# A change to a kernel

A Trainium2 kernel in raw Bass. Each change is traced through the code before it is run; then its result is given, and at the end why.

## The inputs

From the reference program:

~~~python
D_MODEL = 1024
BATCH = 1
SEQ = 512
DEPTH = 2
DEC_BATCH = 8
DEC_SEQ = 16
PAST_LEN = 256
CHUNK = 64
D_PLE = 256
D_FF = 2816
N_EVEN = (DEPTH + 1) // 2
N_ODD = DEPTH // 2
H_A = 4
DK_A = 128
DV_A = 128
CONV_A = 4
QKV_A = H_A * (2 * DK_A + DV_A)
H_B = 4
DK_B = 128
DV_B = 128
CONV_C = 3
MIX_EVEN = H_A * DV_A + H_B * DV_B
EPS = 1e-6
kernel_name = "hybrid_gdn_mlstm_shortconv_stream_step"
_drawn_inputs = setup_inputs
def setup_inputs(seed: int = 0) -> dict:
    key = jax.random.key(seed)
    ks = jax.random.split(key, 32)
    nrm = lambda k, s, sc: jax.random.normal(k, s, jnp.float32) * sc
    dt = jnp.exp(jax.random.uniform(ks[20], (N_EVEN, H_A), jnp.float32, np.log(1e-3), np.log(1e-1)))
    return {
        "x_prompt": nrm(ks[0], (BATCH, SEQ, D_MODEL), 1.0),
        "x_sample": nrm(ks[1], (DEC_BATCH, DEC_SEQ, D_MODEL), 1.0),
        "state_gdn_conv": nrm(ks[2], (N_EVEN, DEC_BATCH, CONV_A - 1, QKV_A), 1.0),
        "state_gdn_S": nrm(ks[3], (N_EVEN, DEC_BATCH, H_A, DK_A, DV_A), 0.1),
        "state_mlstm_C": nrm(ks[4], (N_EVEN, DEC_BATCH, H_B, DK_B, DV_B), 0.1),
        "state_mlstm_n": nrm(ks[5], (N_EVEN, DEC_BATCH, H_B, DK_B), 0.1),
        "state_mlstm_m": nrm(ks[6], (N_EVEN, DEC_BATCH, H_B), 1.0),
        "state_conv": nrm(ks[7], (N_ODD, DEC_BATCH, CONV_C - 1, D_MODEL), 1.0),
        "p_prompt": nrm(ks[8], (DEPTH, BATCH, SEQ, D_PLE), 1.0),
        "p_sample": nrm(ks[9], (DEPTH, DEC_BATCH, DEC_SEQ, D_PLE), 1.0),
        "norm_g": 1.0 + nrm(ks[10], (DEPTH, 4, D_MODEL), 0.02),
        "final_norm": 1.0 + nrm(ks[11], (D_MODEL,), 0.02),
        "ffn_w_gu": nrm(ks[12], (DEPTH, 2, D_MODEL, 2 * D_FF), D_MODEL ** -0.5),
        "ffn_w_d": nrm(ks[13], (DEPTH, 2, D_FF, D_MODEL), D_FF ** -0.5),
        "w_ple": nrm(ks[14], (DEPTH, D_PLE, D_MODEL), D_PLE ** -0.5),
        "w_ple_gate": nrm(ks[15], (DEPTH, D_MODEL, D_MODEL), D_MODEL ** -0.5),
        "w_in_even": nrm(ks[16], (N_EVEN, D_MODEL, sum(_even_split_sizes())), D_MODEL ** -0.5),
        "gdn_conv_w": nrm(ks[17], (N_EVEN, CONV_A, QKV_A), CONV_A ** -0.5),
        "gdn_a_log": jnp.log(jax.random.uniform(ks[18], (N_EVEN, H_A), jnp.float32, 1.0, 16.0)),
        "gdn_dt_bias": dt + jnp.log(-jnp.expm1(-dt)),
        "gdn_norm_w": 1.0 + nrm(ks[19], (N_EVEN, DV_A), 0.02),
        "mlstm_b_i": nrm(ks[21], (N_EVEN, H_B), 0.1),
        "mlstm_b_f": jnp.linspace(3.0, 6.0, H_B, dtype=jnp.float32)[None, :] + nrm(ks[22], (N_EVEN, H_B), 0.1),
        "mlstm_norm_w": 1.0 + nrm(ks[23], (N_EVEN, H_B * DV_B), 0.02),
        "w_out_even": nrm(ks[24], (N_EVEN, MIX_EVEN, D_MODEL), MIX_EVEN ** -0.5),
        "w_in_odd": nrm(ks[25], (N_ODD, D_MODEL, 3 * D_MODEL), D_MODEL ** -0.5),
        "conv_c_w": nrm(ks[26], (N_ODD, CONV_C, D_MODEL), CONV_C ** -0.5),
        "w_out_odd": nrm(ks[27], (N_ODD, D_MODEL, D_MODEL), D_MODEL ** -0.5),
    }
def setup_inputs(seed=0):
    import zlib
    import numpy as np
    out = dict(_drawn_inputs(seed))
    spreads = {}
    factors = {'final_norm': 2.824, 'gdn_norm_w': 6.08, 'mlstm_b_i': 4.322, 'mlstm_norm_w': 6.622}
    for name, (base, spread) in spreads.items():
        noise = np.random.default_rng([zlib.crc32(name.encode()), seed]).standard_normal(out[name].shape)
        drawn = base * np.exp(spread * noise) if base else spread * noise
        out[name] = __import__('jax').numpy.asarray(drawn.astype(out[name].dtype))
    for name, factor in factors.items():
        out[name] = (out[name] * factor).astype(out[name].dtype)
    return out
~~~

## The kernel

This version passes the check below. Parts that the changes do not touch are left out, as marked.

~~~python
import concourse.bass as bass
from concourse import mybir
from contextlib import ExitStack
def stream_step(nc, ins, outs):
    fp32 = mybir.dt.float32
    fp32r = mybir.dt.float32r
    ALU = mybir.AluOpType
    ACT = mybir.ActivationFunctionType
    P = 128
    BATCH, SEQ, D = ins["x_prompt"].shape
    DECB, DECT, _ = ins["x_sample"].shape
    DEPTH = ins["norm_g"].shape[0]
    DFF = ins["ffn_w_d"].shape[2]
    DPLE = ins["w_ple"].shape[1]
    HA, DK = ins["state_gdn_S"].shape[2:4]
    HB = ins["state_mlstm_C"].shape[2]
    assert BATCH == 1 and DECB * DECT == P and SEQ % P == 0 and HA == HB == 4 and DK == P
    T = SEQ + P
    HT = T // 2
    NTILE = T // P
# ... lines 21 to 25 left out
    KA, KC = ins["gdn_conv_w"].shape[1], ins["conv_c_w"].shape[1]
    EPS = 1e-6
    NA = 3 * HA
    LVL = 7
    LVLS = 4
    MW = P + 1
    ctx = ExitStack()
    with ctx:
# ... lines 34 to 38 left out
        def sb(name, shape, dt=fp32):
            size = 4
            for s in shape[1:]:
                size *= s
            place[0] = -(-place[0] // 32) * 32
            t = at(name, shape, place[0], dt)
            place[0] += size
            assert place[0] <= 229344, (name, place[0])
            return t
        def sem(name):
            return ctx.enter_context(nc.semaphore(name))
# ... lines 50 to 75 left out
        sg = at("sg", [P, HA, DECB, P], place[0] - 4 * HB * DECB * MW)
# ... lines 77 to 89 left out
        VS8 = at("VS8", [P, 8, HA * P], XH0)
        spread_c = at("spread_c", [P, DECB, P], XH0 + 8 * 4 * HA * P)
        stc = at("stc", [P, HB, DECB, MW], XL0)
# ... lines 93 to 97 left out
        W9 = sb("W9", [P, 9, HA * MW])
# ... lines 99 to 115 left out
        R1 = sb("R1", [P, T])
        nout = at("nout", [P, (HB + 1) * P], place[0] - PIECE)
        R0 = place[0]
        R2 = sb("R2", [P, T])
# ... lines 120 to 122 left out
        ccstate = sb("ccstate", [P, KD, DECB * CC])
        cccoll = at("cccoll", [P, KD, CC + DECB * CC], R0)
        ident = sb("ident", [P, P])
# ... lines 126 to 131 stand in the diff
        vec2 = sb("vec2", [P, NV2])
        vneg = sb("vneg", [P, NV1])
        one = sb("one", [P, 1])
        eps = sb("eps", [P, 1])
        wg = sb("wg", [P, KD, 16])
        gcol = sb("gcol", [P, 8])
        GC = 64 + HA - 32
        gcols = sb("gcols", [P, GC])
        kcol = sb("kcol", [P, 8])
        small = sb("small", [4, 8])
        m0 = sb("m0", [4, DECB])
        mfin = sb("mfin", [4, 1 + DECB])
        NSEG = SEQ // P + DECB
        minr = sb("minr", [4, NSEG])
        ps = [ctx.enter_context(nc.psum_tensor(f"ps{i}", [P, 2, 512], fp32)) for i in range(4)]
        dt_, ig_, fg_, hf_ = rtmp
        sq_, hi_, ct_ = (qkv[:, 2 * NA - 4 + i, :] for i in range(3))
        def halves(tok):
            return tok.rearrange("p (a b) -> p a b", a=2)
        def bank(i):
# ... lines 152 to 163 stand in the diff
            return VS8[:, i, :].rearrange("p (h t) -> p h t", h=HA)
        def z_at(q, c):
            if q < 2:
# ... lines 167 to 181 left out
        def W(i):
            return W9[:, i, 0:HA * P].rearrange("p (h t) -> p h t", h=HA)
# ... lines 184 to 215 left out
        dve_own = sem("dve_own")
# ... lines 217 to 236 left out
        z_out = sem("z_out")
# ... lines 238 to 246 left out
        o_gated = sem("o_gated")
        o_high = sem("o_high")
# ... lines 249 to 259 stand in the diff
        m_final = sem("m_final")
        y_in = sem("y_in")
# ... lines 262 to 279 left out
        core = {k: sem("core_" + k) for k in (
            "bcast",
            "prod", "expin", "c0", "x0", "xt0",
            "gam", "eg",
            "kk", "np", "tr", "ktr",
            "kend", "ctl", "x6", "xr",
# ... lines 286 to 295 left out
        ms_pe, ms_act, ms_dve = sem("ms_pe"), sem("ms_act"), sem("ms_dve")
        MS_PE = "gates qin qk floor kend vt kt den nsum".split()
        MS_ACT = "gates qin floor kend vt kt den".split()
        MS_DVE = "gates qk q nq kend n out".split()
# ... lines 300 to 414 left out
        def ple_stage(i):
# ... lines 416 to 425 left out
            for what, o in s["order"]:
# ... lines 427 to 429 left out
                ends = i == DEPTH - 1 and o >= KD - 2
# ... lines 431 to 473 left out
        core_stage = next(s for s in stages if s["kind"] == "core")
# ... lines 475 to 564 left out
        def _(sp):
# ... lines 566 to 606 left out
            for s in stages:
# ... lines 608 to 613 left out
                elif s["kind"] in ("down", "ple", "odd_in", "even_in"):
                    count = {"down": KD, "ple": 2 * KD, "odd_in": 3 * KD, "even_in": 2 * NA + 1}[s["kind"]]
                    for n in range(max(ahead, s["n0"]), s["n0"] + count):
# ... lines 617 to 621 left out
                        if "p_layer" in s and n == s["n0"] + 3:
                            sp.wait_ge(prod_done, 7 * len([p for p in units[:units.index(("block", n))] if p[0] == "pair"]))
                            i = s["p_layer"]
                            sp.dma_start(pstage[:, 0:NTILE - 1, :], ins["p_prompt"][i, 0].rearrange("(t p) d -> p t d", p=P)).then_inc(p_loaded, 16)
                            sp.dma_start(pstage[:, NTILE - 1, :], ins["p_sample"][i].rearrange("b t d -> (b t) d")).then_inc(p_loaded, 16)
# ... lines 627 to 634 left out
                elif s["kind"] == "core":
                    z0 = s["z0"]
# ... lines 637 to 644 left out
                    sp.wait_ge(job_done, done_at(block_job[z0 + 7]))
                    for h in range(HB):
                        sp.dma_start(stc[:, h, :, 0:P], ins["state_mlstm_C"][0, :, h].rearrange("b k v -> k b v")).then_inc(c_loaded, 16)
                        with nc.allow_non_contiguous_dma(reason="normalisers as a column"):
                            sp.dma_start(stc[:, h, :, P:MW], ins["state_mlstm_n"][0, :, h].rearrange("b (k o) -> k b o", o=1)).then_inc(c_loaded, 16)
                    sp.wait_ge(ml_dve, len(ML_DVE) * (NTILE - 1))
                    for h in range(HA):
                        sp.dma_start(sg[:, h], ins["state_gdn_S"][0, :, h].rearrange("b k v -> k b v")).then_inc(states_loaded, 16)
# ... lines 653 to 655 left out
                    sp.wait_ge(core["up"], NTILE - 1)
                    sp.dma_start(outs["gdn_S_p"][0, 0].rearrange("h k v -> k h v"), pS[:]).then_inc(out_stored, 16)
                    sp.dma_start(outs["mlstm_C_p"][0, 0].rearrange("h k v -> k h v"), pC[:, :, 0:P]).then_inc(out_stored, 16)
                    for h in range(HA):
                        sp.wait_ge(s_added, h + 1)
                        sp.dma_start(outs["gdn_S_s"][0, :, h].rearrange("b k v -> k b v"), sg[:, h]).then_inc(out_stored, 16)
                        sp.wait_ge(c_added, h + 1)
                        sp.dma_start(outs["mlstm_C_s"][0, :, h].rearrange("b k v -> k b v"), stc[:, h, :, 0:P]).then_inc(out_stored, 16)
# ... lines 664 to 673 left out
            sp.wait_ge(out_stored, (2 + 2 + 2 + HA + HB + 2 + 2 + NTILE) * 16)
        @block.gpsimd
        def _(pool):
            own = [0]
            def step(ins_):
                own[0] += 1
                ins_.then_inc(pool_own, 1)
                pool.wait_ge(pool_own, own[0])
            def select(out, pattern, base_, mult, op):
                step(pool.affine_select(out=out, in_=out, compare_op=op, fill=0.0, base=base_, pattern=pattern,
                                        channel_multiplier=mult))
            step(pool.memset(ident[:], 0.0))
            step(pool.affine_select(out=ident[:], in_=ident[:], compare_op=ALU.not_equal, fill=1.0, base=0,
                                    pattern=[[-1, P]], channel_multiplier=1))
            step(pool.memset(one[:], 1.0))
            pool.sem_inc(ident_ready, 1)
            step(pool.memset(R1[:], 0.0))
            step(pool.memset(incl[:], 1.0))
            for g in range(2):
                select(incl[:, g, :], [[1, P]], 0, -1, ALU.is_ge)
            select(incl[:, 1, :], [[-DECT, DECB], [0, DECT]], 0, 1, ALU.is_ge)
# ... lines 695 to 700 stand in the diff
                    w = 1 << l
                    v = level[:, l, :]
                    if P // (2 * w) > 1:
                        select(v, [[-2 * w, P // (2 * w)], [0, 2 * w]], 0, 1, ALU.is_ge)
                    select(v, [[2 * w, P // (2 * w)], [0, 2 * w]], w - 1, -1, ALU.is_ge)
                    step(pool.memset(v.rearrange("p (b w) -> p b w", w=2 * w)[:, :, 0:w], 0.0))
                pool.sem_inc(pool_consts, 1)
            def low(n, kt):
                slot = raw_pos["block", n]
# ... lines 710 to 721 stand in the diff
                    quadh = ring(whi, n).rearrange("p k (q c) -> p k q c", q=4)[:, :, :, 0:4].bitcast(fp32)
                    pool.tensor_tensor(quad, wg[:].rearrange("p k (q c) -> p k q c", q=4), quadh,
# ... lines 724 to 729 left out
        def _(pe):
# ... lines 731 to 873 left out
            def z_fill(s, filled, count):
                xh_, xl_ = s["side"]
                for at_ in range(filled[0], filled[0] + count):
# ... lines 877 to 880 left out
                    if m == 0:
                        if c == 0:
                            pe.wait_ge(lo_ready, n + 1)
                        if half % 4 != 2 and half:
                            pe.wait_ge(z_out, half - (half % 4 == 3))
# ... lines 886 to 891 left out
            def delta_tile(s, filled, t):
# ... lines 893 to 936 left out
                per_head(3, lambda h: pS[:, h], lambda h: W(0)[:, h]).then_inc(core["ks"], 1)
                z_fill(s, filled, 7)
                pe.wait_ge(core["rT"], t + 1)
                pe.wait_ge(z_out, 4 * t + 3)
# ... lines 941 to 947 left out
                pe.wait_ge(core["utok"], t + 1)
# ... lines 949 to 953 left out
            def o_sums(first):
                pe.wait_ge(o_squared, first + HA)
                steps = [(q, c, piece) for q in range(first, first + HA) for c in range(2) for piece in norm_chunks(q, c)]
                for i, (q, c, (off, w, row)) in enumerate(steps):
                    last = pe.matmul(bank(1 - first // HA)[0:6 * HA, 0:w], pick[:, 6 * HA - 1 - row:12 * HA - 1 - row],
                                     o_squares(q)[:, c, off:off + w], start=(i == 0), stop=(i == len(steps) - 1), skip_group_check=True)
                last.then_inc(o_summed, 1)
            def o_spread(q):
                out = ps[3] if q < HA else ps[1 + q % 2]
                pe.wait_ge(o_inverse, 1 + q // HA)
                if q == 0:
                    pe.wait_ge(ms_dve, MS_DVE.index("out") + 1)
# ... lines 966 to 972 stand in the diff
                    for off, w, row in norm_chunks(q, c):
                        last = pe.matmul(out[:, c, off:off + w], ident[0:6 * HA, row:row + 1].to_broadcast([6 * HA, P]), rrow[:, q // HA, 0:w],
                                         start=True, stop=True)
                last.then_inc(o_broad, 1)
            def sample_tile():
                t, w = NTILE - 1, DECT
# ... lines 979 to 983 left out
                pe.wait_ge(z_out, 4 * t)
# ... lines 985 to 1022 left out
                last.then_inc(core["ks"], 1)
# ... lines 1024 to 1036 left out
                pe.wait_ge(core["utok"], t + 1)
                per_head(0, lambda h: W(1)[:, h], lambda h: W(5)[:, h]).then_inc(core["o"], 1)
                state_c(0)
# ... lines 1040 to 1059 stand in the diff
                pe.wait_ge(o_used, HA)
                for k in range(HA):
                    o_spread(HA + k)
                    if k == 0:
                        pe.wait_ge(ms_dve, MS_DVE.index("n") + 1)
                        pe.wait_ge(o_root, 2)
                        pe.transpose(bank(0)[0:HB, P:2 * P], pC[:, :, P], ident[:])
                        for h in range(HB):
                            last = pe.transpose(bank(1)[0:DECB, h * P:(h + 1) * P], stc[:, h, :, P], ident[:])
                        last.then_inc(n_moved, 1)
                    mm(n, hi, lo, first=hidden, part=(k, k + 1))
                pe.wait_ge(states_done, 2)
                mm(n + 1, hi, lo, part=(0, HA))
                mm(n, hi, lo, first=hidden, part=(HA, KD))
# ... lines 1074 to 1097 stand in the diff
                q = qkv[:, 8:8 + HB, tile(NTILE - 1)]
                hs = h * P
                if h == 0:
                    pe.wait_ge(ms_act, MS_ACT.index("vt") + 1)
                    pe.wait_ge(ms_dve, MS_DVE.index("q") + 1)
                pe.matmul(bank(7)[:, hs:hs + P], VS(5)[:, h], VS(3)[:, h], start=True, stop=False)
                for b in range(DECB):
                    last = pe.matmul(bank(7)[:, hs + b * w:hs + (b + 1) * w], stc[:, h, b, 0:P], q[:, h, b * w:(b + 1) * w],
                                     start=False, stop=(b == DECB - 1))
                last.then_inc(num_done, 1)
            def sample_part(part):
                t = NTILE - 1
# ... lines 1110 to 1114 left out
                elif part in ("qin", "floor", "kend"):
                    if part == "qin":
                        pe.wait_ge(gcol_kept, 1)
                    else:
                        pe.wait_ge(ms_act, MS_ACT.index("qin" if part == "floor" else "floor") + 1)
                    last = spread(7, R2, {"qin": 32, "floor": 64, "kend": 96}[part], t)
                elif part == "qk":
                    pe.wait_ge(ms_dve, MS_DVE.index("gates") + 1)
                    last = per_head(6, lambda h: k[:, h], lambda h: q[:, h])
                elif part == "vt":
                    pe.wait_ge(ms_dve, MS_DVE.index("qk") + 1)
                    for h in range(HB):
                        last = pe.transpose(bank(6)[:, h * P:(h + 1) * P], v[:, h], ident[:])
                elif part == "kt":
                    pe.wait_ge(ms_dve, MS_DVE.index("kend") + 1)
                    for h in range(HB):
                        last = pe.transpose(bank(6)[:, h * P:(h + 1) * P], VS(4)[:, h], ident[:])
                elif part == "den":
                    pe.wait_ge(ms_act, MS_ACT.index("kt") + 1)
                    pe.wait_ge(ms_dve, MS_DVE.index("nq") + 1)
                    for h in range(HB):
                        hs = h * P
# ... lines 1137 to 1145 stand in the diff
                def state_update(b, h0):
                    for h in (h0, h0 + 1):
                        last = pe.matmul(bank(b)[:, (h - h0) * MW:(h - h0 + 1) * MW], V(6)[:, h], V8[:, 5, h * MW:(h + 1) * MW],
# ... lines 1149 to 1306 left out
        def _(act):
# ... lines 1308 to 1447 left out
            for s in stages:
# ... lines 1449 to 1581 left out
                elif kind == "even_in":
# ... lines 1583 to 1600 left out
                    for a, b_, c, bias, sgn in rows_:
                        own(act.activation(b_, a, ACT.Abs, bias=bias, scale=sgn).then_inc(act_own, 1), act_own)
                    for a, b_, c, bias, sgn in rows_:
                        own(act.activation(b_, b_, ACT.Exp, scale=-1.0).then_inc(act_own, 1), act_own)
                    prep_next(n + NA + 2, 2)
                    for a, b_, c, bias, sgn in rows_:
                        own(act.activation(b_, b_, ACT.Ln, bias=1.0).then_inc(act_own, 1), act_own)
                        own(act.activation(c, a, ACT.Relu, bias=bias, scale=sgn).then_inc(row_act, 1), row_act)
# ... lines 1609 to 1618 left out
                elif kind == "core":
                    z0 = s["z0"]
                    def z_copy(half):
# ... lines 1622 to 1627 left out
                        act.copy(z_at(Z_ORDER[i], c), bank([5, 5, 4, 5][half % 4])[:, 0:HT].rearrange("p (i j) -> p i j", i=4)).then_inc(z_out, 1)
                        if c:
                            act.sem_inc(slot_free[j % 4], 1)
                    for t in range(NTILE - 1):
# ... lines 1632 to 1639 left out
                        for l in range(1, L):
# ... lines 1641 to 1646 left out
                            if l == 4 and t:
                                prep(z0 + [4, 6, 8][t - 1])
                        z_copy(4 * t + 2)
                        act.wait_ge(core["rt"], t + 1)
                        act.copy(W(8), heads(4)).then_inc(core["rtok"], 1)
                        act.wait_ge(core["u"], t + 1)
                        act.copy(W(1), heads(3)).then_inc(core["utok"], 1)
# ... lines 1654 to 1669 stand in the diff
                        if first:
                            act.wait_ge(o_summed, 1)
                        for q in range(first, first + HA):
                            act.activation(o_squares(q), halves(qkv[:, 16 + q, :]), ACT.Square).then_inc(o_squared, 1)
                    def o_roots(first):
                        act.wait_ge(o_summed, 1 + first // HA)
                        act.activation(rrow[:, first // HA], bank(1 - first // HA)[0:6 * HA, 0:P], ACT.Sqrt, scale=1.0 / P,
# ... lines 1677 to 1679 left out
                    for h in range(HA):
                        own(act.activation(W(1)[:, h], heads(1)[:, h], ACT.Relu, scale=-1.0, bias=gcols[:, h:h + 1]).then_inc(act_own, 1), act_own)
                    act.activation(W(1), W(1), ACT.Exp, scale=-1.0).then_inc(core["gam"], 1)
# ... lines 1683 to 1688 left out
                    act.wait_ge(ms_dve, MS_DVE.index("gates") + 1)
                    act.activation(VS(0), VS(0), ACT.Exp).then_inc(ms_act, 1)
                    act.wait_ge(ms_pe, MS_PE.index("qin") + 1)
                    act.activation(VS(1), heads(7), ACT.Exp).then_inc(ms_act, 1)
                    for q in range(2 * HA):
                        if q % HA == 0:
                            act.wait_ge(z_scaled, 4 * (NTILE - 1) if q else 10)
                        act.activation(z_both(q), z_both(q), ACT.Silu if q < HA else ACT.Sigmoid).then_inc(z_act, 1)
                    act.wait_ge(ms_pe, MS_PE.index("floor") + 1)
                    act.activation(VS(2), heads(7), ACT.Exp).then_inc(ms_act, 1)
                    act.wait_ge(core["rt"], t + 1)
                    act.copy(W(8), heads(4)).then_inc(core["rtok"], 1)
                    act.wait_ge(ms_pe, MS_PE.index("kend") + 1)
                    act.activation(VS(4), heads(7), ACT.Exp).then_inc(ms_act, 1)
# ... lines 1703 to 1726 stand in the diff
                        act.copy(hh[:, q, :], qkv[:, 16 + q, :]).then_inc(o_high, 1)
                    for q in range(HA):
# ... lines 1729 to 1778 left out
        def _(dve):
# ... lines 1780 to 1782 left out
            def mul(out, a, b):
                o1(dve.tensor_tensor(out, a, b, ALU.mult))
# ... lines 1785 to 1794 left out
            def sums_13(p):
# ... lines 1796 to 1799 left out
                dve.tensor_tensor(wsum[:, 1:3], up[:, :, 0], up[:, 0, 1].unsqueeze(1).to_broadcast([P, 2, KH, P]),
                                  ALU.add).then_inc(dve_own, 1)
                own.counts[dve_own.name] = own.counts.get(dve_own.name, 0) + 1
                return own.counts[dve_own.name]
            def sums_2(p, after):
                dve.wait_ge(dve_own, after)
                dve.tensor_tensor(wsum[:, 0], wsum[:, 1], quarter(p, 2), ALU.add).then_inc(sums_ready, 1)
            def sums_4(p):
                dve.wait_ge(sums_ready, 2 * p + 1)
                dve.tensor_tensor(quarter(p, 1), wsum[:, 0], quarter(p, 3), ALU.add).then_inc(sums_ready, 1)
# ... lines 1810 to 1846 left out
            def square_sum(p, j):
                dve.wait_ge(sq_ready, 8 * p + j + 1)
                src = [qcopy, stt][j % 2][:]
                sm = sumsq_done if j == KD - 1 else dve_own
# ... lines 1851 to 1858 left out
            def tail(s):
# ... lines 1860 to 1875 left out
                def add_square(unit, o, part):
                    c = cols(part)
                    sm = tail_sum if o == KD - 1 else dve_own
# ... lines 1879 to 1890 left out
                def scale(t):
# ... lines 1892 to 1933 left out
            def delta_head(t):
# ... lines 1935 to 1938 left out
                for h in range(HA):
                    sm = core["expin"] if h == HA - 1 else dve_own
# ... lines 1941 to 1993 left out
            def keep_state(t, decay):
                dve.wait_ge(core["o"], t + 1)
                for h in range(HA):
                    sm = core["up"] if h == HA - 1 else dve_own
                    own(dve.scalar_tensor_tensor(pS[:, h], pS[:, h], decay[:, h:h + 1], heads(3)[:, h], ALU.mult, ALU.add).then_inc(sm, 1), sm)
            def sample_tile():
# ... lines 2000 to 2003 left out
                scale = float(DK) ** -0.5
                L = LVLS
                li, l2 = (LVL - 1) * t, (LVL - 2) * t
                def ms(ins_):
                    own(ins_.then_inc(ms_dve, 1), ms_dve)
# ... lines 2009 to 2037 left out
                dve.wait_ge(ms_pe, MS_PE.index("gates") + 1)
                dve.wait_ge(job_done, done_at(block_job[core_stage["z0"] + 7]))
# ... lines 2040 to 2051 left out
                dve.wait_ge(ms_act, MS_ACT.index("gates") + 1)
                mul(VS(0), VS(0), incl[:, 1, :].unsqueeze(1).to_broadcast([P, HB, P]))
                dve.wait_ge(ms_pe, MS_PE.index("qk") + 1)
                ms(dve.scalar_tensor_tensor(VS(3), heads(6), scale, VS(0), ALU.mult, ALU.mult))
                dve.wait_ge(ms_act, MS_ACT.index("qin") + 1)
# ... lines 2057 to 2060 left out
                for h in range(HB):
                    ins_ = dve.tensor_tensor(VS(7)[:, h].rearrange("p (b t) -> p b t", t=DECT), bq[:, h].rearrange("p (b t) -> p b t", t=DECT),
                                             stc[:, h, :, P:MW].to_broadcast([P, DECB, DECT]), ALU.mult)
                    (ms if h == HB - 1 else o1)(ins_)
                dve.wait_ge(core["ks"], t + 1)
                o1(dve.memset(pick, 0.0))
                o1(dve.memset(pick[:, 6 * HA - 1:6 * HA], 1.0))
                for h in range(HA):
                    sm = core["rT"] if h == HA - 1 else dve_own
                    own(dve.tensor_tensor(W(6)[:, h], v[:, h], state_products(h)[:, 1], ALU.subtract).then_inc(sm, 1), sm)
                for h in range(HA):
                    sm = p_kept if h == HA - 1 else dve_own
                    own(dve.tensor_copy(W(4)[:, h], state_products(h)[:, 0]).then_inc(sm, 1), sm)
                dve.wait_ge(ms_act, MS_ACT.index("kend") + 1)
# ... lines 2075 to 2097 stand in the diff
                c1 = NV2 - 1 - HB
                def normalise(q_):
                    o = qkv[:, 16 + q_, :]
                    w_ = vec2[:, NV2 - 1:NV2] if q_ < HA else vec2[:, c1 + q_ - HA:c1 + q_ - HA + 1]
                    out = ps[3] if q_ < HA else ps[1 + q_ % 2]
                    dve.wait_ge(o_broad, q_ + 1)
                    own(dve.scalar_tensor_tensor(halves(o), halves(o), w_, out[:, :, 0:HT], ALU.mult, ALU.mult).then_inc(o_used, 1), o_used)
                    dve.wait_ge(z_act, q_ + 1)
                    o4 = o.rearrange("p (c i j) -> p c i j", c=2, i=4)
                    own(dve.tensor_tensor(o4, o4, z_both(q_), ALU.mult).then_inc(o_gated, 1), o_gated)
# ... lines 2108 to 2150 stand in the diff
                    normalise(q_)
                for q_ in range(HA, 2 * HA):
                    low(q_)
            def mlstm_part(t, part):
                z = slice(t * P, (t + 1) * P)
                q, k, v = (qkv[:, a:a + HB, z] for a in (8, 12, 20))
                scale = float(DK) ** -0.5
                if part == "gates":
                    dve.wait_ge(ml_pe, ml(ML_PE, t, "gates"))
                    o1(dve.tensor_copy(gcol[:, 4:8], bank(7)[:, 96:100]))
                    for h in range(HB):
                        sm = ml_dve if h == HB - 1 else dve_own
                        own(dve.tensor_scalar(V(0)[:, h], heads(6)[:, h], gcol[:, 4 + h:5 + h], 0.0, ALU.add, ALU.min).then_inc(sm, 1), sm)
                elif part == "qk":
# ... lines 2165 to 2167 left out
                    own(dve.scalar_tensor_tensor(V(3), heads(6), scale, V(0), ALU.mult, ALU.mult).then_inc(ml_dve, 1), ml_dve)
                elif part == "q":
                    dve.wait_ge(ml_act, ml(ML_ACT, t, "qin"))
                    o1(dve.memset(V8[:, 5, :].rearrange("p (h c) -> p h c", h=HB)[:, :, P:MW], 1.0))
                    own(dve.scalar_tensor_tensor(q, q, scale, V(1), ALU.mult, ALU.mult).then_inc(ml_dve, 1), ml_dve)
# ... lines 2173 to 2177 left out
                else:
                    dve.wait_ge(ml_pe, ml(ML_PE, t, part))
                    b, h0 = (6, 0) if part == "up0" else (7, 2)
                    for h in (h0, h0 + 1):
                        sm = dve_own if h == h0 else ml_dve
                        own(dve.scalar_tensor_tensor(pC[:, h], pC[:, h], V(1)[:, h, P - 1:P], bank(b)[:, (h - h0) * MW:(h - h0 + 1) * MW],
                                                     ALU.mult, ALU.add).then_inc(sm, 1), sm)
            o1(dve.memset(eps[:], EPS))
            for s in stages:
# ... lines 2187 to 2229 left out
                elif kind == "gu":
                    p0, count = s["p0"], s["count"]
                    def gate_sum(q):
# ... lines 2233 to 2235 left out
                        dve.tensor_tensor(halves(gt[:]), P2(j), halves(pcopy[:]), ALU.add).then_inc(slot_free[j % 4], 1)
# ... lines 2237 to 2355 left out
                elif kind == "down":
                    for o in range(KD):
                        j = block_job[s["n0"] + o]
                        done(j)
                        sm = x_new if s["last"] else dve_own
# ... lines 2361 to 2363 left out
                            own(dve.scalar_tensor_tensor(x[:, o, :], ut[:], s["scale"], x[:, o, :], ALU.mult, ALU.add).then_inc(sm, 1), sm)
                        else:
                            own(dve.scalar_tensor_tensor(halves(x[:, o, :]), P2(j), s["scale"], halves(x[:, o, :]),
                                                         ALU.mult, ALU.add).then_inc(sm, 1), sm)
# ... lines 2368 to 2378 left out
                        if o == 1 and "pT" in s:
                            for q, j in enumerate(s["pT"]):
                                done(j)
                                for c, z in ((0, slice(0, SEQ)), (1, slice(SEQ, T))):
# ... lines 2383 to 2385 left out
                                    sm = h_ready if c else dve_own
# ... lines 2387 to 2389 left out
                elif kind == "even_in":
# ... lines 2391 to 2395 left out
                    for b in range(NA):
# ... lines 2397 to 2408 left out
                        sm = coll_ready if b == NA - 1 else dve_own
# ... lines 2410 to 2414 left out
                        for w in range(1, KA):
                            sm = conv_in if w == KA - 1 else dve_own
# ... lines 2417 to 2426 left out
                    for j, a, b in ((s["coll"][0], 0, 8), (s["coll"][1], 8, NA)):
                        done(j)
                        for c in range((b - a) // 4):
                            sm = dve_own
# ... lines 2431 to 2540 left out
                elif kind == "odd_in":
# ... lines 2542 to 2544 left out
                    for b in range(KD):
# ... lines 2546 to 2559 left out
                        sm = coll_ready if b == KD - 1 else dve_own
# ... lines 2561 to 2569 left out
                    for b in range(KD):
# ... lines 2571 to 2574 left out
                        if b == 0:
# ... lines 2576 to 2578 left out
                            for c in range(2):
                                sm = coll_out if c else dve_own
# ... lines 2581 to 2586 left out
def kernel(**inputs):
# ... lines 2588 to 2592 left out
    for name, value in inputs.items():
        a = np.ascontiguousarray(value)
        arrays["in_" + name] = a
        ins[name] = nc.dram_tensor("in_" + name, a.shape, mybir.dt.from_np(a.dtype), kind="ExternalInput").ap()
    xp, xs = arrays["in_x_prompt"].shape, arrays["in_x_sample"].shape
    conv, S, C = (arrays["in_state_" + k].shape for k in ("gdn_conv", "gdn_S", "mlstm_C"))
# ... lines 2599 to 2607 left out
~~~

## The check

Each version is built for the chip and then run in the instruction-level simulator with its race detector on. The run must end, and the outputs must be finite and agree with the reference within bounds. A version can fail by a data race, a semaphore race, a deadlock, NaN or inf, wrong values, a read of memory that it has not written, or a refusal by the build. The simulator fills memory that was never written with NaN and refuses most reads of bytes that still belong to an earlier tile. The race detector takes semaphore waits and drains, with what follows from them, as order. Queue order serves between TensorE's matmuls and transposes, except in the row-tile case below; on another engine it does not order a compute instruction's write after an earlier compute instruction's read, whatever the distance. It also counts as data races, when nothing orders them, two engines on one PSUM bank and 32-partition quadrant, reads included; two matmuls from different row tiles of one tiling mode into one bank and quadrant; and two Pool instructions in which different Q7 cores both read or both write the same 16 partitions, the cores being counted from each operand's start partition. A wait on an engine's compute instruction covers its earlier compute instructions. Most reads of SBUF or PSUM bytes last written under another tensor's name are refused, padding included.

## Change 1, to the kernel above

~~~diff
--- before.py
+++ after.py
@@ -126,6 +126,8 @@
         level = sb("level", [P, LVL, P])
         incl = sb("incl", [P, 2, P])
         bmask = sb("bmask", [P, DECB])
+        fold = sb("fold", [P, DECB // 2])
+        parity = sb("parity", [P, 2])
         NV1 = DEPTH * 4 * KD + KD
         NV2 = KA * NA + KC * KD + HB + 1
         vec1 = sb("vec1", [P, NV1])
@@ -152,12 +154,12 @@
             return ps[i // 2][:, i % 2, :]
         def heads(i):
             return bank(i).rearrange("p (h t) -> p h t", h=HA)
-        def wide(a):
-            return W9[:, a:a + 2, :].rearrange("p a b -> p (a b)")[:, 0:DECB * P].rearrange("p (b c) -> p b c", b=DECB)
-        def spread_u(h):
-            return wide((4, 6)[h % 2])
-        def spread_v(h):
-            return [spread_c[:], wide(6), spread_c[:], VS8[:, 3:5, :].rearrange("p a (b c) -> p (a b) c", c=P)][h]
+        spread_u = W9[:, 6:8, :].rearrange("p a b -> p (a b)")[:, 0:2 * HA * P].rearrange("p (s h v) -> p s h v", s=2, h=HA)
+        spread_v = spread_c[:].rearrange("p (s h) v -> p s h v", s=2)
+        def quad(r):
+            return slice(32 * r, 32 * r + 32)
+        def pair_of(r, i):
+            return bank(2 + r)[:, i * 2 * P:(i + 1) * 2 * P]
         rrow = VS8[0:6 * HA, 7, 0:2 * P].rearrange("p (s t) -> p s t", s=2)
         pick = R2[:, 0:12 * HA - 1]
         def VS(i):
@@ -249,11 +251,11 @@
         v_spread = sem("v_spread")
         c_product = sem("c_product")
         num_done = sem("num_done")
-        u_first = sem("u_first")
         o_kept = sem("o_kept")
         gcol_kept = sem("gcol_kept")
         c_added = sem("c_added")
         s_added = sem("s_added")
+        s_decayed = sem("s_decayed")
         p_kept = sem("p_kept")
         n_moved = sem("n_moved")
         c_loaded = sem("c_loaded")
@@ -695,6 +697,8 @@
             step(pool.memset(bmask[:], 1.0))
             select(bmask[:], [[-DECT, DECB]], 0, 1, ALU.is_ge)
             select(bmask[:], [[DECT, DECB]], DECT - 1, -1, ALU.is_ge)
+            step(pool.tensor_tensor(fold[:], bmask[:, 0:DECB // 2], bmask[:, DECB // 2:], ALU.add))
+            step(pool.tensor_tensor(parity[:], fold[:, 0:2], fold[:, 2:4], ALU.add))
             def levels():
                 step(pool.memset(level[:], 1.0))
                 for l in range(LVL):
@@ -710,12 +714,19 @@
                 pool.wait_ge(hi_ready, n + 1)
                 pool.tensor_tensor(ring(wlo, n), raw[:, slot, 0:kt, :], ring(whi, n).bitcast(fp32),
                                    ALU.subtract).then_inc(lo_ready, 1)
+            def decays():
+                pool.wait_ge(core["ks"], NTILE)
+                for h in range(HA):
+                    ends = W(2)[:, h].rearrange("p (b t) -> p b t", t=DECT)[:, :, DECT - 1:DECT].to_broadcast([P, DECB, P])
+                    pool.tensor_tensor(sg[:, h], sg[:, h], ends, ALU.mult).then_inc(s_decayed, 1)
             n = 2
             pool.wait_ge(lo_ready, 2)
             while n < NB:
                 kt = blocks[n][1]
                 if n == 12:
                     levels()
+                if n == core_stage["z0"] + 9:
+                    decays()
                 if blocks[n][0][0] is None:
                     pool.wait_ge(hi_ready, n + 1)
                     quad = ring(wlo, n).rearrange("p k (q c) -> p k q c", q=4)[:, :, :, 0:4]
@@ -966,7 +977,7 @@
                 elif q < HA:
                     pe.wait_ge(o_used, q)
                 elif q < HA + 2:
-                    pe.wait_ge([c_added, s_added][q - HA], HA)
+                    pe.wait_ge(s_added, HA)
                 else:
                     pe.wait_ge(o_used, q - 1)
                 for c in range(2):
@@ -1040,20 +1051,17 @@
                 sample_num(2)
                 sample_num(3)
                 sample_part("den")
-                state_c(1)
+                o_sums(0)
                 sample_part("nsum")
-                o_sums(0)
                 state_s(0)
+                o_spread(0)
+                o_spread(1)
                 state_c(2)
-                o_spread(0)
-                state_s(1)
-                o_spread(1)
-                state_c(3)
                 o_spread(2)
+                o_spread(3)
+                pe.wait_ge(ms_dve, MS_DVE.index("n") + 1)
+                o_sums(HA)
                 state_s(2)
-                o_spread(3)
-                o_sums(HA)
-                state_s(3)
             def first_blocks(s):
                 n, (hi, lo) = s["n0"], s["hid"]
                 hidden = (h_ready, s["hbase"])
@@ -1074,24 +1082,23 @@
                 mm(n + 1, hi, lo, part=(HA, KD))
                 pe.wait_ge(o_used, 2 * HA)
             def state_c(h):
-                pe.wait_ge(v_spread, h + 1)
                 if h == 0:
+                    pe.wait_ge(v_spread, 1)
                     pe.wait_ge(p_kept, 1)
                     pe.wait_ge(ms_act, MS_ACT.index("kt") + 1)
                 else:
-                    pe.wait_ge(c_added, h)
-                for c in range(2):
-                    last = pe.matmul(ps[1][:, c, :], VS(6)[:, h], spread_v(h)[:, c * 4:(c + 1) * 4, :], start=True, stop=True)
+                    pe.wait_ge(s_added, h)
+                for h_ in (h, h + 1):
+                    for r_ in range(4):
+                        last = pe.matmul(pair_of(r_, h_ - h), VS(6)[quad(r_), h_], spread_v[quad(r_), :, h_], start=True, stop=True)
                 last.then_inc(c_product, 1)
             def state_s(h):
                 if h == 0:
-                    pe.wait_ge(u_first, 1)
-                    pe.wait_ge(ms_dve, MS_DVE.index("n") + 1)
-                else:
-                    pe.wait_ge(core["uexp"], h)
-                    pe.wait_ge(s_added, h)
-                for c in range(2):
-                    last = pe.matmul(ps[2][:, c, :], W(3)[:, h], spread_u(h)[:, c * 4:(c + 1) * 4, :], start=True, stop=True)
+                    pe.wait_ge(core["uexp"], 1)
+                pe.wait_ge(c_added, h + 2)
+                for h_ in (h, h + 1):
+                    for r_ in range(4):
+                        last = pe.matmul(pair_of(r_, h_ - h), W(3)[quad(r_), h_], spread_u[quad(r_), :, h_], start=True, stop=True)
                 last.then_inc(core["sup"], 1)
             def sample_num(h):
                 w = DECT
@@ -1137,9 +1144,8 @@
                         pe.matmul(bank(6)[:, hs:hs + P], one[:].to_broadcast([P, P]), VS(3)[:, h], start=True, stop=False)
                         last = pe.matmul(bank(6)[:, hs:hs + P], one[:].to_broadcast([P, P]), VS(7)[:, h], start=False, stop=True)
                 else:
-                    pe.wait_ge(z_out, 4 * (NTILE - 1))
                     for h in range(HB):
-                        last = pe.matmul(bank(5)[:, h * DECB:(h + 1) * DECB], VS(6)[:, h], bmask[:], start=True, stop=True)
+                        last = pe.matmul(bank(0)[:, h * DECB:(h + 1) * DECB], VS(6)[:, h], bmask[:], start=True, stop=True)
                 last.then_inc(ms_pe, 1)
             def mlstm_part(t, part):
                 q, k, v = (qkv[:, a:a + HB, tile(t)] for a in (8, 12, 20))
@@ -1654,16 +1660,13 @@
                         z_copy(4 * t + 3)
                     t = NTILE - 1
                     li = (LVL - 1) * t
-                    def spread_state(h):
-                        if h == 2:
-                            act.wait_ge(c_product, 1)
-                        for b in range(DECB):
-                            last = act.activation(spread_v(h)[:, b, :], VS(5)[:, h], ACT.Copy, scale=bmask[:, b:b + 1])
+                    def spread_state():
+                        for q in range(2):
+                            last = act.activation(spread_v[:, q], VS(5), ACT.Copy, scale=parity[:, q:q + 1])
                         last.then_inc(v_spread, 1)
-                    def spread_correction(h):
-                        act.wait_ge(c_product, 2) if h == 1 else act.wait_ge(core["sup"], h - 1)
-                        for b in range(DECB):
-                            last = act.activation(spread_u(h)[:, b, :], W(1)[:, h], ACT.Copy, scale=bmask[:, b:b + 1])
+                    def spread_correction():
+                        for q in range(2):
+                            last = act.activation(spread_u[:, q], W(1), ACT.Copy, scale=parity[:, q:q + 1])
                         last.then_inc(core["uexp"], 1)
                     def o_square(first):
                         act.wait_ge(o_new, 1 + first // HA)
@@ -1703,24 +1706,19 @@
                     act.wait_ge(ms_pe, MS_PE.index("vt") + 1)
                     act.copy(VS(5), heads(6)).then_inc(ms_act, 1)
                     act.wait_ge(ms_act, MS_ACT.index("vt") + 1)
-                    spread_state(0)
+                    spread_state()
                     act.wait_ge(core["u"], t + 1)
                     act.copy(W(1), heads(4)).then_inc(core["utok"], 1)
                     act.wait_ge(ms_pe, MS_PE.index("kt") + 1)
                     act.copy(VS(6), heads(6)).then_inc(ms_act, 1)
-                    spread_state(1)
+                    act.wait_ge(core["utok"], t + 1)
+                    spread_correction()
                     o_square(0)
-                    spread_state(2)
                     act.wait_ge(ms_pe, MS_PE.index("den") + 1)
                     act.activation(VS(0), heads(6), ACT.Abs).then_inc(ms_act, 1)
-                    act.wait_ge(core["utok"], t + 1)
-                    spread_correction(1)
-                    spread_state(3)
                     o_roots(0)
-                    spread_correction(2)
                     o_square(HA)
                     prep(z0 + 9)
-                    spread_correction(3)
                     def o_cast(q):
                         if q % HA == 0:
                             act.wait_ge(o_gated, q + HA)
@@ -2075,23 +2073,24 @@
                 ms(dve.tensor_tensor(VS(4), VS(4), bk, ALU.mult))
                 def last_of(gate_):
                     return gate_.rearrange("p (b t) -> p b t", t=DECT)[:, :, DECT - 1:DECT].to_broadcast([P, DECB, P])
-                def decay_s(h):
-                    mul(sg[:, h], sg[:, h], last_of(W(2)[:, h]))
                 def decay_c(h):
                     dve.wait_ge(num_done, h + 1)
                     mul(stc[:, h, :, 0:P], stc[:, h, :, 0:P], last_of(VS(1)[:, h]))
                 def add_c(h):
-                    dve.wait_ge(c_product, h + 1)
+                    dve.wait_ge(c_product, h // 2 + 1)
                     for c in range(2):
                         sm = c_added if c else dve_own
-                        own(dve.tensor_tensor(stc[:, h, 4 * c:4 * c + 4, 0:P], stc[:, h, 4 * c:4 * c + 4, 0:P],
-                                              ps[1][:, c, :].rearrange("p (b v) -> p b v", v=P), ALU.add).then_inc(sm, 1), sm)
+                        old = stc[:, h, 4 * c:4 * c + 4, 0:P].rearrange("p (a s) v -> p a s v", s=2)
+                        own(dve.tensor_tensor(old, old, ps[1 + c][:, :, h % 2 * 2 * P:(h % 2 + 1) * 2 * P].rearrange("p a (s v) -> p a s v", s=2),
+                                              ALU.add).then_inc(sm, 1), sm)
                 def add_s(h):
-                    dve.wait_ge(core["sup"], h + 1)
+                    dve.wait_ge(s_decayed, h + 1)
+                    dve.wait_ge(core["sup"], h // 2 + 1)
                     for c in range(2):
                         sm = s_added if c else dve_own
-                        own(dve.tensor_tensor(sg[:, h, 4 * c:4 * c + 4], sg[:, h, 4 * c:4 * c + 4],
-                                              ps[2][:, c, :].rearrange("p (b v) -> p b v", v=P), ALU.add).then_inc(sm, 1), sm)
+                        old = sg[:, h, 4 * c:4 * c + 4].rearrange("p (a s) v -> p a s v", s=2)
+                        own(dve.tensor_tensor(old, old, ps[1 + c][:, :, h % 2 * 2 * P:(h % 2 + 1) * 2 * P].rearrange("p a (s v) -> p a s v", s=2),
+                                              ALU.add).then_inc(sm, 1), sm)
                 def inverse(i):
                     dve.wait_ge(o_root, 1 + i)
                     own(dve.reciprocal(rrow[:, i], rrow[:, i]).then_inc(o_inverse, 1), o_inverse)
@@ -2108,43 +2107,39 @@
                 def low(q_):
                     dve.wait_ge(o_high, q_ + 1)
                     own(dve.tensor_tensor(hl[:, q_, :], qkv[:, 16 + q_, :], hh[:, q_, :].bitcast(fp32), ALU.subtract).then_inc(h_ready, 1), h_ready)
-                for h in range(HA):
-                    decay_s(h)
                 decay_c(0)
                 decay_c(1)
                 dve.wait_ge(core["o"], t + 1)
                 own(dve.tensor_tensor(v, W(4), heads(0), ALU.add).then_inc(o_new, 1), o_new)
                 add_c(0)
-                own(dve.tensor_tensor(spread_u(0), W(1)[:, 0].unsqueeze(1).to_broadcast([P, DECB, P]),
-                                      bmask[:].unsqueeze(2).to_broadcast([P, DECB, P]), ALU.mult).then_inc(u_first, 1), u_first)
+                add_c(1)
                 decay_c(2)
                 decay_c(3)
                 dve.wait_ge(ms_act, MS_ACT.index("den") + 1)
                 o1(dve.tensor_tensor(VS(0), VS(0), VS(2), ALU.max))
                 o1(dve.reciprocal(VS(0), VS(0)))
                 own(dve.tensor_tensor(bv, heads(7), VS(0), ALU.mult).then_inc(o_new, 1), o_new)
-                add_c(1)
+                add_s(0)
+                add_s(1)
                 dve.wait_ge(ms_pe, MS_PE.index("nsum") + 1)
                 n_, ends = stc[:, :, :, P], VS(1).rearrange("p h (b t) -> p h b t", t=DECT)[:, :, :, DECT - 1]
                 mul(W(0)[:, :, 0:DECB], n_, ends)
-                ms(dve.tensor_tensor(n_, W(0)[:, :, 0:DECB], bank(5)[:, 0:HB * DECB].rearrange("p (h b) -> p h b", h=HB), ALU.add))
+                ms(dve.tensor_tensor(n_, W(0)[:, :, 0:DECB], bank(0)[:, 0:HB * DECB].rearrange("p (h b) -> p h b", h=HB), ALU.add))
                 dve.sem_inc(ms_dve, 1)
                 own.counts[ms_dve.name] += 1
                 inverse(0)
-                add_s(0)
                 normalise(0)
+                normalise(1)
                 add_c(2)
-                normalise(1)
-                add_s(1)
+                add_c(3)
                 normalise(2)
-                add_c(3)
                 normalise(3)
                 add_s(2)
                 low(0)
                 low(1)
+                add_s(3)
                 low(2)
                 inverse(1)
-                add_s(3)
                 normalise(4)
                 low(3)
                 for q_ in range(HA + 1, 2 * HA):
~~~

### Trace

1. Hunks in order.
- New SBUF `fold` [128,4] and `parity` [128,2].
- `spread_u` becomes a view [p,2,4,128] of W9 rows 6:8. `spread_v` becomes a view [p,2,4,128] of `spread_c`. `quad(r)` is 32 partitions. `pair_of(r,i)` is bank 2+r, columns i·256 to (i+1)·256.
- Semaphore `u_first` removed, `s_decayed` added.
- Pool builds `fold` and `parity` from `bmask`.
- Pool `decays()` scales `sg` by W(2) ends at block z0+9, after `core["ks"]`≥5.
- `o_spread` 4 and 5 wait `s_added`≥4.
- PE order changed; `ms_dve`≥"n"+1 precedes `o_sums(HA)`.
- `state_c`/`state_s` do two heads as K=32 row-tile matmuls into banks 2–5.
- "nsum" moves from bank 5 to bank 0; its `z_out` wait goes.
- ACT spreads by `parity`, once each, reordered.
- DVE `add_c`/`add_s` read ps[1], ps[2]; `decay_s` and the `u_first` product go; order changed.

2. Values. With DECT=16, DECB=8, `bmask[p,b]`=1 for b=p//16. `fold[:,j]`=b j + b j+4. `parity[:,0]`=fold0+fold2 covers even b, `parity[:,1]` odd b. Quadrant r holds batches 2r (s=0) and 2r+1 (s=1). `pair_of(r,i)` is [128 k, (s v)=256]; the rhs `spread_v[quad(r_), :, h_]` is [32,2,128]. `add_c` half c reads ps[1+c] bank a, so r=2c+a, and `old` batch is 4c+2a+s=2r+s. The indices agree. `wide` spans 2·4·129=1032 ≥1024 columns.

3. Row tiles. Do different row tiles meet in one bank? In `state_c`, r_=0..3 go to banks 2,3,4,5 for h_, then again for h_+1: each bank only ever gets row tile r. The Trainium skill, "PSUM — Partial Sum Buffer", states that different row tiles may not write one bank at once; here each has its own. `o_spread` uses K=24 from partition 0, but for q<4 writes ps[3] (banks 6,7), and `o_sums` writes banks 1,0 with K=128. For q=4,5 (ps[1], ps[2]) it waits `s_added`≥4, which follows the last `state_s`. Both `start=True` writes in a bank are single matmuls on disjoint columns, so cleared bits lose no data.

4. Banks 2–5 in turn. `c_added` and `s_added` rise by 1 per head.
- `state_c(0)`: `p_kept`≥1; `add_c(0)`,`add_c(1)` wait `c_product`≥1; `c_added`=2.
- `state_s(0)` waits `c_added`≥2; `add_s(0,1)` wait `sup`≥1; `s_added`=2.
- `state_c(2)` waits `s_added`≥2; `add_c(2,3)` wait `c_product`≥2; `c_added`=4.
- `state_s(2)` waits `c_added`≥4; `add_s(2,3)` wait `sup`≥2.
Each write follows the reads of both earlier heads.

5. First use of banks 4 and 5 by `state_c(0)`, which before wrote only banks 2,3. Bank 4 is last read by `act.copy(W(1), heads(4))`. ACT follows it with `act.copy(VS(6), heads(6)).then_inc(ms_act, 1)` ("kt"), and `state_c(0)` waits `ms_act`≥"kt"+1; PE also waited `core["utok"]`≥5. `z_copy` reads bank 5, the last time in `z_copy(15)`; PE's `sample_tile` has `pe.wait_ge(z_out, 4 * t)`=16, equal to the removed `4 * (NTILE - 1)`. The banks behind `state_products` are defined in lines left out; their reads end at `p_kept`.

6. Bank 0 for "nsum". The last reader is DVE `tensor_tensor(v, W(4), heads(0))`, raising `o_new` to 1. ACT `o_square(0)` waits `o_new`≥1, and `o_sums(0)` waits `o_squared`≥4, now ahead of "nsum". That chain orders it. `o_sums(HA)` writes bank 1−1=0 after `ms_dve`≥"n"+1, the DVE read of the sums. ACT `o_roots(0)` reads bank 1 only. Bank 0 is held in order.

7. `spread_u` over W9 rows 6,7 (W(6), W(7)). W(6) is written by DVE up to `core["rT"]`; its PE reader lies in lines left out, upstream of `rt` and `u`. `spread_correction` follows `act.wait_ge(core["u"], 5)` and `utok`≥5, so PE instructions up to `u` are complete. The later `o` matmul reads W(1), W(5), outside rows 6–7. `state_s(0)` waits `uexp`≥1. `spread_state` follows the "vt" wait, as `spread_state(0)` did; `spread_c` starts at XH0+16384, past VS8, and is written whole once. Both views are fully written before reading.

8. Pool `decays()`. Operands are SBUF from partition 0, legal for GpSimd, each core on its own 16 partitions. Is `sg` loaded, and W(2) written, by `ks`≥5? `ks` counts four `delta_tile` increments plus the sample one: 5. DVE's old `decay_s` stood after the same `dve.wait_ge(core["ks"], t + 1)`. PE's matmuls reading `sg` ahead of `ks` are left out, as is any `states_loaded` wait and the writer of W(2). The four heads touch disjoint `sg[:, h]` and share only reads of different W(2) heads. `add_s(h)` waits `s_decayed`≥h+1; the Trainium skill, "GPSIMD Engine Reference", says completion needs all eight cores, so the wait covers the write. The store waits `s_added`.

9. Does `decays()` block Pool ahead of something `ks` needs? It stands before `low(z0+9)`. z blocks z0..z0+7 have their `low` earlier in the loop, and `prep(z0+8)` runs at t=3 on ACT. `prep(z0 + 9)` sits late in ACT's sample section, after `ks`, so `low(z0+9)` could not finish sooner anyway. Whether the loop steps land on n=z0+9 depends on lines 724–729, left out; the printed loop tests each n like `n == 12`.

10. Cycle check.
- PE `state_c(0)` needs `v_spread`, "kt": ACT gives both before `spread_correction`.
- "den" needs "kt", "nq". `o_sums(0)` needs `o_square(0)`, needing `o_new`=1, needing `core["o"]`, issued earlier.
- ACT Abs needs PE "den", ahead of `o_sums(0)`.
- DVE: `add_c(0,1)`, decays 2,3, "den", `o_new`=2, `add_s(0,1)` needs `state_s(0)`, needing `c_added`=2, given.
- `o_spread(0)` needs `o_inverse`=1 and "out", after "nsum", given. `o_spread(1)` needs `o_used`=1. `state_c(2)` needs `s_added`=2. DVE `normalise(0,1)`, `add_c(2,3)`, `normalise(2,3)` match PE's order.
- `o_sums(HA)` needs `o_square(4)`: `o_new`=2, `o_summed`=1. `state_s(2)` follows, then `add_s(2)`, `low(0)`.
- `low(0)` needs `o_high`, after `o_gated`≥4 and `prep(z0+9)`; neither waits on `add_s(3)`.
No cycle appears.

11. Bank 7 and 6 reuse. `o_spread(0)` waits "out", after the `heads(7)` read and the Abs of bank 6. `decay_c(2,3)` still precede `add_c(2,3)` under `own` waits. `ms_pe` order den, nsum is unchanged.

12. Weighing. The printed lines show no certain fault: indices match, every bank 2–5 handover has a wait, and bank 0 is chained. The riskiest new access is Pool's in-place scaling of `sg`, closed by `pool.wait_ge(core["ks"], NTILE)` and `dve.wait_ge(s_decayed, h + 1)`, with the wait for its loads in unseen lines. A data race there is the leading residual risk, a missed `decays()` call next. The version is expected to pass.

Verdict before the run: it passes the check (chance of passing: 70 in 100).

### Result

The version passed the check. It also gave the right result on a Trainium2 chip.

## Why change 1 passed

A near version failed with a data race:

~~~text
PsumBankConflict: PSUM bank conflict (core 0): DVE READ(ps2) and the earlier PE WRITE(ps2) both use PSUM bank 5, partitions 0-31, and nothing orders them: the earlier instruction is PE instruction #5535 and engine DVE is only synchronized with PE instructions through #5531.
Prior Instruction I-7753 :  PE Matmult out=[dt.float32@ps2_set+792:[[1024, 128], [1, 8]]] in=[dt.float32@bmask_108_set:[[8, 128], [1, 8]], dt.float32@VS8_80_set+3456:[[4096, 128], [1, 128]]] start_tensor_calc=True stop_tensor_calc=True tile_size=(128, 128) tile_position=(0, 0)  update:S[ms_pe]++1
[cut]
~~~

From that version to this one (the hunks that bear on the fault; 7 others are left out):

~~~diff
--- before.py
+++ after.py
@@ -1043,18 +1052,15 @@
                 sample_num(3)
                 sample_part("den")
-                state_c(1)
+                o_sums(0)
                 sample_part("nsum")
-                o_sums(0)
                 state_s(0)
+                o_spread(0)
+                o_spread(1)
                 state_c(2)
-                o_spread(0)
-                state_s(1)
-                o_spread(1)
-                state_c(3)
                 o_spread(2)
+                o_spread(3)
+                pe.wait_ge(ms_dve, MS_DVE.index("n") + 1)
+                o_sums(HA)
                 state_s(2)
-                o_spread(3)
-                o_sums(HA)
-                state_s(3)
             def first_blocks(s):
                 n, (hi, lo) = s["n0"], s["hid"]
@@ -1082,16 +1088,16 @@
                     pe.wait_ge(ms_act, MS_ACT.index("kt") + 1)
                 else:
-                    pe.wait_ge(c_added, h)
-                for r_ in range(4):
-                    last = pe.matmul(bank(2 + r_)[:, 0:2 * P], VS(6)[quad(r_), h], spread_v[quad(r_), :, h], start=True, stop=True)
+                    pe.wait_ge(s_added, h)
+                for h_ in (h, h + 1):
+                    for r_ in range(4):
+                        last = pe.matmul(pair_of(r_, h_ - h), VS(6)[quad(r_), h_], spread_v[quad(r_), :, h_], start=True, stop=True)
                 last.then_inc(c_product, 1)
             def state_s(h):
                 if h == 0:
                     pe.wait_ge(core["uexp"], 1)
-                    pe.wait_ge(ms_dve, MS_DVE.index("n") + 1)
-                else:
-                    pe.wait_ge(s_added, h)
-                for r_ in range(4):
-                    last = pe.matmul(bank(2 + r_)[:, 2 * P:4 * P], W(3)[quad(r_), h], spread_u[quad(r_), :, h], start=True, stop=True)
+                pe.wait_ge(c_added, h + 2)
+                for h_ in (h, h + 1):
+                    for r_ in range(4):
+                        last = pe.matmul(pair_of(r_, h_ - h), W(3)[quad(r_), h_], spread_u[quad(r_), :, h_], start=True, stop=True)
                 last.then_inc(core["sup"], 1)
             def sample_num(h):
@@ -1139,7 +1145,6 @@
                         last = pe.matmul(bank(6)[:, hs:hs + P], one[:].to_broadcast([P, P]), VS(7)[:, h], start=False, stop=True)
                 else:
-                    pe.wait_ge(z_out, 4 * (NTILE - 1))
                     for h in range(HB):
-                        last = pe.matmul(bank(5)[:, 2 * P + h * DECB:2 * P + (h + 1) * DECB], VS(6)[:, h], bmask[:], start=True, stop=True)
+                        last = pe.matmul(bank(0)[:, h * DECB:(h + 1) * DECB], VS(6)[:, h], bmask[:], start=True, stop=True)
                 last.then_inc(ms_pe, 1)
             def mlstm_part(t, part):
@@ -2069,22 +2074,21 @@
                 def last_of(gate_):
                     return gate_.rearrange("p (b t) -> p b t", t=DECT)[:, :, DECT - 1:DECT].to_broadcast([P, DECB, P])
-                def decay_s(h):
-                    mul(sg[:, h], sg[:, h], last_of(W(2)[:, h]))
                 def decay_c(h):
                     dve.wait_ge(num_done, h + 1)
                     mul(stc[:, h, :, 0:P], stc[:, h, :, 0:P], last_of(VS(1)[:, h]))
                 def add_c(h):
-                    dve.wait_ge(c_product, h + 1)
+                    dve.wait_ge(c_product, h // 2 + 1)
                     for c in range(2):
                         sm = c_added if c else dve_own
                         old = stc[:, h, 4 * c:4 * c + 4, 0:P].rearrange("p (a s) v -> p a s v", s=2)
-                        own(dve.tensor_tensor(old, old, ps[1 + c][:, :, 0:2 * P].rearrange("p a (s v) -> p a s v", s=2),
+                        own(dve.tensor_tensor(old, old, ps[1 + c][:, :, h % 2 * 2 * P:(h % 2 + 1) * 2 * P].rearrange("p a (s v) -> p a s v", s=2),
                                               ALU.add).then_inc(sm, 1), sm)
                 def add_s(h):
-                    dve.wait_ge(core["sup"], h + 1)
+                    dve.wait_ge(s_decayed, h + 1)
+                    dve.wait_ge(core["sup"], h // 2 + 1)
                     for c in range(2):
                         sm = s_added if c else dve_own
                         old = sg[:, h, 4 * c:4 * c + 4].rearrange("p (a s) v -> p a s v", s=2)
-                        own(dve.tensor_tensor(old, old, ps[1 + c][:, :, 2 * P:4 * P].rearrange("p a (s v) -> p a s v", s=2),
+                        own(dve.tensor_tensor(old, old, ps[1 + c][:, :, h % 2 * 2 * P:(h % 2 + 1) * 2 * P].rearrange("p a (s v) -> p a s v", s=2),
                                               ALU.add).then_inc(sm, 1), sm)
                 def inverse(i):
@@ -2117,19 +2120,18 @@
                 o1(dve.reciprocal(VS(0), VS(0)))
                 own(dve.tensor_tensor(bv, heads(7), VS(0), ALU.mult).then_inc(o_new, 1), o_new)
-                add_c(1)
+                add_s(0)
+                add_s(1)
                 dve.wait_ge(ms_pe, MS_PE.index("nsum") + 1)
                 n_, ends = stc[:, :, :, P], VS(1).rearrange("p h (b t) -> p h b t", t=DECT)[:, :, :, DECT - 1]
                 mul(W(0)[:, :, 0:DECB], n_, ends)
-                ms(dve.tensor_tensor(n_, W(0)[:, :, 0:DECB], bank(5)[:, 2 * P:2 * P + HB * DECB].rearrange("p (h b) -> p h b", h=HB), ALU.add))
+                ms(dve.tensor_tensor(n_, W(0)[:, :, 0:DECB], bank(0)[:, 0:HB * DECB].rearrange("p (h b) -> p h b", h=HB), ALU.add))
                 dve.sem_inc(ms_dve, 1)
                 own.counts[ms_dve.name] += 1
                 inverse(0)
-                add_s(0)
                 normalise(0)
+                normalise(1)
                 add_c(2)
-                normalise(1)
-                add_s(1)
+                add_c(3)
                 normalise(2)
-                add_c(3)
                 normalise(3)
                 add_s(2)
~~~

The tightest place is PSUM banks 2–5. The row-tile `state_c`/`state_s` matmuls now fill all four banks and DVE reads them through `ps[1 + c]`. The rule, in the Trainium skill "PSUM — Partial Sum Buffer" and in the message alike: two engines on one bank and quadrant collide even on disjoint columns, so the two must be kept apart by bank or quadrant, or ordered by a wait.

The near version kept "nsum" at `bank(5)[:, 2 * P + h * DECB:...]`. Its message names that matmul: input `bmask`, update `ms_pe`, offset 792 = 512 + 256 + 3·8 in ps2, so bank 5, h=3. The DVE reader is not printed. It is likely `add_c(1)`, which read `ps[2][:, :, 0:2 * P]` after `c_product`≥2 only, while "nsum" was issued right after `state_c(1)`. In the original kernel `add_c` read only `ps[1]`, banks 2 and 3.

Here "nsum" writes `bank(0)`, after `o_sums(0)`, whose `o_squared` wait follows `o_new`≥1, the `heads(0)` read. `pe.wait_ge(ms_dve, MS_DVE.index("n") + 1)` holds `o_sums(HA)` off bank 0. In banks 2–5, `pe.wait_ge(c_added, h + 2)` and `pe.wait_ge(s_added, h)` make each `state_c`/`state_s` write after `state_c(0)` follow both earlier heads' DVE reads. The near version on a chip: not run.

The trace in hindsight. Steps 4 and 6 decided it: the handover counts `c_added` 2, `s_added` 2, `c_added` 4, `s_added` 4 recount correctly, and the bank 0 chain covers the very matmul the near version's message names. Steps 2, 5, 7, 8 and 9 rested partly on left-out lines: the wait making `parity` visible to ACT, the banks of `state_products`, the PE reader of W(6), the wait for the load of `sg` and the writer of W(2), and whether the Pool loop reaches n=z0+9. The pass settles these for the check. The trace ranked Pool's scaling of `sg` riskiest; the near version shows bank 5 sharing was the live danger.

To carry over. When matmul outputs spread over more PSUM banks, list every other PE write into those banks and check that each is ordered against every DVE or ACT read of the same bank and quadrant, since disjoint columns do not separate them.
